# A change to a kernel

A Trainium2 kernel in Tile. Each change is traced through the code before it is run; then its result is given, and at the end why.

## The inputs

From the reference program:

~~~python
D_MODEL = 1024
BATCH = 1
SEQ = 512
DEPTH = 1
DEC_BATCH = 1
DEC_SEQ = 64
PAST_LEN = 512
CHUNK = 64
N_HEADS = 16
KV_HEADS = 4
HEAD_DIM = 64
GROUP = N_HEADS // KV_HEADS
WINDOW = 128
N_WIN_CHUNKS = WINDOW // CHUNK
BAND = WINDOW + CHUNK
CONV_W = 31
D_CONV = D_MODEL
D_FF = ((8 * D_MODEL // 3 + 255) // 256) * 256
NUM_BUCKETS = 32
MAX_DISTANCE = 128
EPS = 1e-6
NEG = -1e30
Q_W = N_HEADS * HEAD_DIM
KV_W = KV_HEADS * HEAD_DIM
IN_W = Q_W + 2 * KV_W + 2 * D_CONV + 2 * D_MODEL
kernel_name = "chunk_causal_hybrid_swa_conformer_step"
_drawn_inputs = setup_inputs
def setup_inputs(seed: int = 0) -> dict:
    key = jax.random.key(seed)
    ks = jax.random.split(key, 32)
    f32 = jnp.float32
    nrm = lambda k, s, sc: jax.random.normal(k, s, f32) * sc
    return {
        "x_prompt": nrm(ks[0], (BATCH, SEQ, D_MODEL), 1.0),
        "x_sample": nrm(ks[1], (DEC_BATCH, DEC_SEQ, D_MODEL), 1.0),
        "cache_k": nrm(ks[2], (DEPTH, DEC_BATCH, WINDOW, KV_HEADS, HEAD_DIM), 1.0),
        "cache_v": nrm(ks[3], (DEPTH, DEC_BATCH, WINDOW, KV_HEADS, HEAD_DIM), 1.0),
        "cache_conv": nrm(ks[4], (DEPTH, DEC_BATCH, CONV_W - 1, D_CONV), 0.5),
        "c_prompt": nrm(ks[5], (BATCH, D_MODEL), 1.0),
        "c_sample": nrm(ks[6], (DEC_BATCH, D_MODEL), 1.0),
        "rel_table": nrm(ks[7], (NUM_BUCKETS, N_HEADS), 0.5),
        "w_ada": nrm(ks[8], (DEPTH, D_MODEL, 6 * D_MODEL), 0.5 * D_MODEL ** -0.5),
        "b_ada": nrm(ks[9], (DEPTH, 6 * D_MODEL), 0.01),
        "norm1_g": 1.0 + nrm(ks[10], (DEPTH, D_MODEL), 0.02),
        "norm2_g": 1.0 + nrm(ks[11], (DEPTH, D_MODEL), 0.02),
        "w_in": nrm(ks[12], (DEPTH, D_MODEL, IN_W), D_MODEL ** -0.5),
        "sink": nrm(ks[13], (DEPTH, N_HEADS), 0.5),
        "w_attn_out": nrm(ks[14], (DEPTH, Q_W, D_MODEL), Q_W ** -0.5),
        "dw_w": nrm(ks[15], (DEPTH, CONV_W, D_CONV), CONV_W ** -0.5),
        "dw_b": nrm(ks[16], (DEPTH, D_CONV), 0.01),
        "conv_ln_g": 1.0 + nrm(ks[17], (DEPTH, D_CONV), 0.02),
        "conv_ln_b": nrm(ks[18], (DEPTH, D_CONV), 0.01),
        "w_conv_out": nrm(ks[19], (DEPTH, D_CONV, D_MODEL), D_CONV ** -0.5),
        "w_out": nrm(ks[20], (DEPTH, D_MODEL, D_MODEL), D_MODEL ** -0.5),
        "w_ffn_up": nrm(ks[21], (DEPTH, D_MODEL, 2 * D_FF), D_MODEL ** -0.5),
        "w_ffn_down": nrm(ks[22], (DEPTH, D_FF, D_MODEL), D_FF ** -0.5),
        "final_g": 1.0 + nrm(ks[23], (D_MODEL,), 0.02),
    }
def setup_inputs(seed=0):
    import zlib
    import numpy as np
    out = dict(_drawn_inputs(seed))
    spreads = {}
    factors = {'rel_table': 5.102,
     'b_ada': 3.868,
     'norm1_g': 2.773,
     'norm2_g': 8.0,
     'sink': 64.0,
     'dw_b': 8.0,
     'conv_ln_g': 23.231,
     'conv_ln_b': 46.683,
     'final_g': 8.078}
    for name, (base, spread) in spreads.items():
        noise = np.random.default_rng([zlib.crc32(name.encode()), seed]).standard_normal(out[name].shape)
        drawn = base * np.exp(spread * noise) if base else spread * noise
        out[name] = __import__('jax').numpy.asarray(drawn.astype(out[name].dtype))
    for name, factor in factors.items():
        out[name] = (out[name] * factor).astype(out[name].dtype)
    return out
~~~

## The kernel

This version passes the check below. Parts that the changes do not touch are left out, as marked.

~~~python
import math
from contextlib import ExitStack
import numpy as np
import concourse.bass as bass
import concourse.tile as tile
from concourse import mybir
from concourse._compat import with_exitstack
from concourse.masks import make_identity
F32 = mybir.dt.float32
BF16 = mybir.dt.bfloat16
F32R = mybir.dt.float32r
AF = mybir.ActivationFunctionType
ALU = mybir.AluOpType
PSUM = bass.MemoryType.PSUM
DRAM = bass.MemoryType.DRAM
P = 128
D = 1024
KT = D // P
NS = 64
NP = 512
NT = NS + NP
CA = 320
CB = NT - CA
HALF = ((0, CA), (CA, NT))
SEG = (((0, NS, 1), (NS, CA, 0)), ((CA, NT, 0),))
HB = NT // 2
HALF2 = ((0, HB), (HB, NT))
SEG2 = (((0, NS, 1), (NS, HB, 0)), ((HB, NT, 0),))
NCH = NT // 64
DFF = 2816
FT = DFF // P
CW = 31
HIST = CW - 1
ZW = HIST + NS + HIST + NP
YW = NT + HIST
EPS = 1e-6
WINDOW = 128
BAND = WINDOW + 64
NB_KEYS = WINDOW + NT
NBLK = NB_KEYS // 64
V_N1, V_N2, V_NF, V_LG, V_LB, V_DB, V_BA, V_DW, V_SK, V_CT = 0, 8, 16, 24, 32, 40, 48, 96, 344, 352
V_W = 368
SH1, SC1, GT1, SH2, SC2, GT2 = 0, 8, 16, 24, 32, 40
N_EARLY = 4
SIDE = 5
LOADS = (0, -1, 1, 2, 3, -2, 4, 5, 6, 7)
ROW_SH = (0, 6)
ROW_AT = 4
COL_SH = tuple(k for k in range(KT) if k not in ROW_SH)
ENG = mybir.EngineType
TAPS = (2, 1, 1)
EARLY, LESS = 8, 2
FCH = ((0, 8), (8, 16), (16, 22))
N_PRE = 8
S_ORDER = (1, 6, 2, 5, 7, 3, 4)
LO_V = ((6, 7), (6, 5, 7, 3))
H2_FROM = 3
ROWS, ROWS_AT = 6, 3
N_GLU = [("g", i) if s == 0 else ("a", i) for i in range(8) for s in range(2)]
N_P0 = [("v", 0), ("k", 0)] + [("q", i) for i in range(4)]
N_P1 = [("v", 1), ("k", 1)] + [("q", 4 + i) for i in range(4)]
N_GA = [("ga", i) for i in range(8)]
N_GB = [("gb", i) for i in range(8)]
N_IN = N_GLU + N_P0 + N_P1 + N_GB[:N_EARLY] + N_GA + N_GB[N_EARLY:]
@with_exitstack
def layer_kernel(ctx: ExitStack, tc: tile.TileContext, a):
    nc = tc.nc
    cp = ctx.enter_context(tc.tile_pool(name="cp", bufs=1))
    ps = ctx.enter_context(tc.tile_pool(name="ps", bufs=1, space=PSUM))
    dr = ctx.enter_context(tc.tile_pool(name="dr", bufs=1, space=DRAM))
    def sb(shape, tag, dt=F32, bufs=1):
        return cp.tile(shape, dt, tag=tag, name=tag, bufs=bufs)
    def bank(tag):
        return ps.tile([P, 512], F32, tag=tag, name=tag)
    def bank2(tag):
        return ps.tile([P, 2, 512], F32, tag=tag, name=tag)
    vec = sb([P, V_W], "vec")
    nc.sync.dma_start(out=vec, in_=a["vec"])
    one = sb([P, P], "one")
    nc.vector.memset(one, 1.0)
    crow = []
    for g in range(2):
        t = sb([P, D], f"kv{2 + g}")
        (nc.vector if g else nc.gpsimd).memset(t, 0.0)
        nc.sync.dma_start(out=t[0:1], in_=a["crow"][:, D * g : D * g + D])
        crow.append(t)
    ident = sb([P, P], "ident")
    make_identity(nc, ident)
    ones = sb([P, P], "ones")
    nc.vector.memset(ones, 1.0 / D)
    one1 = sb([1, P], "one1")
    nc.vector.memset(one1, 1.0)
# ... lines 93 to 97 left out
    nc.vector.memset(epsc, EPS)
    def rstd_rows(out, sqs, n, mk, whole=True):
        c = {CA: 80, CB: 128, HB: 96}[n]
        m = n // c
        st = out[:c, 504 : 504 + m]
        rs = sb([P, 4], "rs", bufs=2)[:c, :m]
        dgs = []
        def zero():
            nc.tensor.matmul(st, lhsT=one1[:, :c], rhs=zc[0:1].to_broadcast([1, m]), start=True, stop=False)
        def add(sq, last):
            for j in range(m):
                nc.tensor.matmul(
                    st[:, j : j + 1], lhsT=sq[:, j * c : j * c + c], rhs=ones[:, 0:1], start=False, stop=last and j == m - 1
                )
        def root():
            nc.scalar.activation(out=rs, in_=st, func=AF.Sqrt, bias=epsc[:c])
            nc.vector.reciprocal(out=rs, in_=rs)
            dg = mk()[:c, :n].rearrange("p (j x) -> p j x", x=c)
            dgs.append(dg)
            for j in range(m):
                if j % 2:
                    nc.scalar.activation(out=dg[:, j], in_=ident[:c, :c], func=AF.Copy, scale=rs[:, j : j + 1])
                else:
                    nc.vector.tensor_scalar(out=dg[:, j], in0=ident[:c, :c], scalar1=rs[:, j : j + 1], scalar2=None, op0=ALU.mult)
        def spread():
            for j in range(m):
                nc.tensor.matmul(out[:, j * c : j * c + c], lhsT=one[:c], rhs=dgs[0][:, j], start=True, stop=True)
            return out[:, :n]
        zero()
        if not whole:
            return add, root, spread
        for i, sq in enumerate(sqs):
            add(sq, i == len(sqs) - 1)
        root()
        return spread()
    def to_psum(cbs, g, tag):
        t = bank2(tag).rearrange("p a b -> p (a b)")
        nc.scalar.copy(out=t, in_=cbs[g])
        cbs[g] = t
    def shift_split(x, o, hi, lo, f, h):
        for s0, s1, g in SEG[h]:
            xs = x[:, s0 - o : s1 - o]
            nc.scalar.activation(out=hi[:, s0:s1], in_=xs, func=AF.Identity, bias=ada[:, f, g : g + 1])
            nc.vector.scalar_tensor_tensor(
                out=lo[:, s0:s1], in0=xs, scalar=ada[:, f, g : g + 1], in1=hi[:, s0:s1].bitcast(F32),
                op0=ALU.add, op1=ALU.subtract,
            )
    def vcol(o, i):
        return vec[:, o + i : o + i + 1]
    ada = sb([P, 48, 2], "ada")
    sc_a = sb([P, 2, KT, 2], "sc_a")
    chunks = []
    for j in range(len(N_IN)):
        chunks.append((("in", j), a["w_in"][j], KT))
    chunks += [(("ao", n), a["w_ao"][n], KT) for n in range(8)]
    chunks += [(("co", n), a["w_co"][n], KT) for n in range(8)]
    chunks += [(("wo", n), a["w_o"][n], KT) for n in range(8)]
    units = []
    for i, (key, _, nk) in enumerate(chunks):
        for k0 in range(0, nk, 4):
            units.append((i, key, k0, min(4, nk - k0), None))
    def add_chunk(key, src, nk, split=True):
        chunks.append((key, src, nk))
        if split:
            for k0 in range(0, nk, 4):
                units.append((len(chunks) - 1, key, k0, min(4, nk - k0), None))
    oldest = {}
    def add_pair(i):
        for x, kind in enumerate("gu"):
            add_chunk(("f" + kind, i), a["w_up"][2 * i + x], KT, False)
        c = len(chunks) - 1
        for m in S_ORDER:
            if i < N_PRE and m < 3:
                continue
            oldest[len(units)] = c if m == 4 else c - 1
            units.append((c, ("st", i, m), 0, 4, (c, m)))
    pre0 = len(chunks)
    for i in range(N_PRE):
        add_chunk(("pre", i), a["w_up"][2 * i], KT, False)
    first_two = [x for i in range(N_PRE + 1) for x in ((i, 1), (i - 1, 2)) if 0 <= x[0] < N_PRE]
    for i, m in first_two:
        oldest[len(units)] = pre0 + max(0, i - (m == 1))
        units.append((pre0 + i, ("st", i, m), 0, 4, (pre0 + i + 1, m)))
    for c, (f0, f1) in enumerate(FCH):
        for i in range(f0, f1):
            add_pair(i)
        for h in range(2 if c == len(FCH) - 1 else 1):
            for n in range(8):
                add_chunk(("fd", n, c, h), a["w_dn"][n][:, f0:f1], f1 - f0)
    units[: 2 * SIDE] = units[0 : 2 * SIDE : 2] + units[1 : 2 * SIDE : 2]
    last_unit = {u[1]: j for j, u in enumerate(units)}
    raws, split = {}, {}
    state = {"raw": 0, "unit": 0}
    RAW, SPL = 4, 4
    hold = {}
    def load_raw():
        i = state["raw"]
        key, src, nk = chunks[i]
        t = sb([P, KT, P], "wraw", bufs=RAW)
        nc.sync.dma_start(out=t[:, :nk], in_=src)
        raws[i] = t
        state["raw"] = i + 1
    sums = {}
    def pair_source(c, m):
        if m in (1, 2):
            return raws[c - 1][:, 4 * m - 4 : 4 * m]
        if m == 4:
            return raws[c][:, 4:8]
        g0, g1, u0, u1 = (raws[c - 1 + x // 2][:, 4 * (x % 2) : 4 * (x % 2) + 4] for x in range(4))
        def total(op, x, y):
            t = pair_sum()
            op(out=t, in0=x, in1=y)
            return t
        if m == 6:
            sums[c, 5] = total(nc.vector.tensor_add, u0, u1)
            sums[c, 6] = total(nc.vector.tensor_sub, sums[c, 5], g0)
        elif m == 7:
            sums[c, 7] = total(nc.vector.tensor_sub, g0, u0)
        elif m == 3:
            sums[c, 3] = total(nc.vector.tensor_sub, g1, sums[c, 6])
        return sums[c, m]
    n_sum = [0]
    def pair_sum():
        n_sum[0] += 1
        return ft([P, 4, P], f"wx{n_sum[0] % 4}")
    def split_unit():
        i, key, k0, n, pair = units[state["unit"]]
        while state["raw"] <= i:
            load_raw()
        src = pair_source(*pair) if pair else raws[i][:, k0 : k0 + n]
        where = hold.get((key, k0))
        if where is None:
            hi = sb([P, 4, P], "whi", F32R, bufs=SPL)[:, :n]
            lo = sb([P, 4, P], "wlo", F32R, bufs=SPL)[:, :n]
        else:
            hi, lo = where()
        nc.scalar.copy(out=hi, in_=src)
        last = key[0] == "fd" and key[2] == len(FCH) - 1
        eng = nc.vector if last or (pair and pair[1] in LO_V[key[1] >= FCH[0][1]]) else nc.gpsimd
        eng.tensor_sub(out=lo, in0=src, in1=hi.bitcast(F32))
        split[key, k0] = (hi, lo)
        state["unit"] += 1
    def weights(key, ahead=2):
        while state["unit"] <= min(len(units) - 1, last_unit[key] + ahead):
            split_unit()
        most = units[last_unit[key]][0] + 1 + RAW
        if state["unit"] < len(units):
            most = min(most, oldest.get(state["unit"], units[state["unit"]][0]) + RAW)
        while state["raw"] < min(len(chunks), most):
            load_raw()
        def w(k, whole=False):
            hi, lo = split[key, k // 4 * 4]
            return hi.rearrange("p k n -> p (k n)") if whole else (hi[:, k % 4], lo[:, k % 4])
        return w
    def mm3(out, w, k, xh, xl, first, last, again=False):
        hi, lo = w(k)
        nc.tensor.matmul(out, lhsT=hi, rhs=xh, start=first, stop=False, skip_group_check=again)
        nc.tensor.matmul(out, lhsT=hi, rhs=xl, start=False, stop=False, skip_group_check=again)
        nc.tensor.matmul(out, lhsT=lo, rhs=xh, start=False, stop=last, skip_group_check=again)
    mmtags = {"l": ["m0", "m1"], "i": 0}
    def mmbank():
        l = mmtags["l"]
        mmtags["i"] += 1
        return bank(l[mmtags["i"] % len(l)])
    def gemm(key, xs, halves=(0, 1)):
        out = []
        for h in halves:
            w = weights(key, 1 + h)
            b = mmbank()
            n = HALF[h][1] - HALF[h][0]
            for k in range(KT):
                xh, xl = xs(k, h)
                mm3(b[:, :n], w, k, xh, xl, k == 0, k == KT - 1)
            out.append(b[:, :n])
        return out
    with tc.tile_pool(name="sp", bufs=1) as sp:
        def st(shape, tag, dt=F32, bufs=1):
            return sp.tile(shape, dt, tag=tag, name=tag, bufs=bufs)
        wat = {}
        def load_wat(k):
            if k % 4 < 2:
                q = sb([P, 2, D], f"qa{2 + k % 4}")
                t = [q[:, 0], q[:, 1].rearrange("p (i n) -> p i n", n=P)]
            else:
# ... lines 282 to 289 left out
        def load_first(k0):
            for i in range(SIDE):
                nc.sync.dma_start(out=raws[i][:, k0 : k0 + 4], in_=a["w_in"][i][:, k0 : k0 + 4])
        def in_pair(tags):
            return tuple(sb([P, 4, P], t, F32R) for t in tags)
        def in_kv(j):
            t = sb([P, 2, 4, P], f"kv{j}", F32R)
            return t[:, 0], t[:, 1]
        for i in range(SIDE):
            raws[i] = sb([P, KT, P], "wraw", bufs=RAW) if i < 3 else st([P, KT, P], f"wraw{i}")
            if i < 4:
                hold[chunks[i][0], 4] = lambda i=i: in_kv(4 + i)
            else:
                hold[chunks[i][0], 0] = lambda: in_pair(("z4", "z5"))
                hold[chunks[i][0], 4] = lambda: in_pair(("z6", "z7"))
        state["raw"] = SIDE
        xt = []
        for q in range(2):
            t = sb([P, 4, NT], f"qa{q}")
            for j in range(4):
                nc.sync.dma_start(out=t[:, j], in_=a["xT"][:, 4 * q + j])
# ... lines 311 to 316 left out
        FULL = ((0, NS, 1), (NS, NT, 0))
        cdram = dr.tile([2, D], F32, tag="cdram", name="cdram")
# ... lines 319 to 328 left out
        def ada_cols(out, wt, cbt, dumps, gs=(0, 1)):
            for g in gs:
                nc.vector.scalar_tensor_tensor(
                    out=dumps[g], in0=wt, scalar=1.0, in1=cbt[g], op0=ALU.mult, op1=ALU.mult,
                    accum_out=out[:, g : g + 1],
                )
        def scales(which, src, bias, norm, k0, k1):
            for k in range(k0, k1):
                nc.vector.scalar_tensor_tensor(
                    out=sc_a[:, which, k], in0=src[:, k], scalar=bias[:, k : k + 1],
                    in1=vcol(norm, k).to_broadcast([P, 2]), op0=ALU.add, op1=ALU.mult,
                )
        def ada_col(k):
            if k in ROW_SH:
                return
            for i in range(KT):
                nc.tensor.matmul(
                    cols[:, 2 * k : 2 * k + 2], lhsT=wat[k][1][:, i], rhs=ct[:, i], start=i == 0, stop=i == KT - 1
                )
        def make_t(k):
            for s0, s1, g in FULL:
                nc.vector.scalar_tensor_tensor(
                    out=xt[k][:, s0:s1], in0=xt[k][:, s0:s1], scalar=sc_a[:, 0, k, g : g + 1],
                    in1=rstd[:, s0:s1], op0=ALU.mult, op1=ALU.mult,
                )
        def shift(k):
            f = SH1 + k
            src = cols[:, 2 * k : 2 * k + 2]
            if k in ROW_SH:
                src = ada[:, f]
                if k == 0:
                    ada_cols(src, wat[k][1], cbs, dumps)
            if k == 0:
                nc.vector.tensor_scalar_add(out=ada[:, f], in0=src, scalar1=vcol(V_BA, f))
            else:
                nc.scalar.activation(out=ada[:, f], in_=src, func=AF.Identity, bias=vcol(V_BA, f))
        def scale(k):
            if k == 0:
                nc.vector.tensor_scalar(
                    out=sc_a[:, 0, k], in0=sc1[:, k], scalar1=vcol(V_N1, k), scalar2=bsn[:, k : k + 1],
                    op0=ALU.mult, op1=ALU.add,
                )
                return
            nc.scalar.activation(
                out=sc_a[:, 0, k], in_=sc1[:, k], func=AF.Identity, scale=vcol(V_N1, k), bias=bsn[:, k : k + 1]
            )
        def row(k, g):
            if k < KT:
                ada_cols(sc1[:, k], wat[k][0], cbs, dumps, (g,))
# ... lines 378 to 394 left out
        def kpass(k, i):
            first, last = k == 0 and i == 0, k == KT - 1 and i == 2
            for h, (c0, c1) in enumerate(HALF):
                for t in range(SIDE):
                    if accs[t][h] is None:
                        continue
                    w = split[chunks[t][0], k // 4 * 4][1 if i == 1 else 0][:, k % 4]
                    x = hl[k] if i == 2 else hh[k]
                    nc.tensor.matmul(
                        accs[t][h], lhsT=w, rhs=x[:, c0:c1], start=first and h == 0, stop=last and (h == 0 or t % 2 == 1)
                    )
        with tc.manual_schedule(engines={ENG.PE, ENG.DVE, ENG.Activation, ENG.Pool}):
# ... lines 407 to 411 left out
            def broadcast(g):
                t = bank2("cva" if g else "sa")
                for j in range(2):
                    nc.tensor.matmul(
                        t[:, j], lhsT=one, rhs=crow[g][:, 512 * j : 512 * j + 512], start=True, stop=True
                    )
                nc.scalar.activation(out=cb[:, g], in_=t.rearrange("p a b -> p (a b)"), func=AF.Silu)
# ... lines 419 to 439 left out
            def keep_up(n):
                for _ in range(n):
                    nc.tensor.matmul(idle, lhsT=zr.to_broadcast([P, P]), rhs=zr.to_broadcast([P, 512]), start=True, stop=True)
            keep_up(6)
            parts_ = [rstd_rows(outs[h], None, c1 - c0, lambda h=h: sb([P, CA], f"gbr{1 - h}" if h else "lsum"), False) for h, (c0, c1) in enumerate(HALF)]
# ... lines 445 to 481 left out
    def hx(k, h):
        c0, c1 = HALF[h]
        return hh[k][:, c0:c1], hl[k][:, c0:c1]
# ... lines 485 to 492 left out
    ap_ = mid.enter_context(tc.tile_pool(name="ap", bufs=1))
    def at(shape, tag, dt=F32, bufs=1):
        return ap_.tile(shape, dt, tag=tag, name=tag, bufs=bufs)
    Z_P = 2 * HIST + NS
    sgs = {}
    def evac_g(h, b):
        c0, c1 = HALF[h]
        if h == 0:
            sgs[0] = at([P, NT], "sv")
        nc.scalar.activation(out=sgs[0][:, c0:c1], in_=b, func=AF.Sigmoid)
    def evac_a(i, h, b):
        z, s = zt[i], sgs[0]
        if h == 0:
            nc.vector.tensor_mul(out=z[:, HIST : HIST + NS], in0=b[:, :NS], in1=s[:, :NS])
            nc.vector.tensor_mul(out=z[:, Z_P : Z_P + CA - NS], in0=b[:, NS:CA], in1=s[:, NS:CA])
            nc.gpsimd.tensor_copy(out=ncv[:, i, 1], in_=z[:, NS : NS + HIST])
        else:
            nc.vector.tensor_mul(out=z[:, Z_P + CA - NS : ZW], in0=b, in1=s[:, CA:NT])
            nc.gpsimd.tensor_copy(out=ncv[:, i, 0], in_=z[:, ZW - HIST : ZW])
            if i:
                pending.append(i)
    pending, active = [], []
    cvtags = {"l": ["cva", "sa"]}
    def run_bg(n, first=None):
        for x in range(n):
            while pending and len(active) < len(cvtags["l"]):
# ... lines 519 to 534 left out
    def conv_done(i, acc):
        nc.scalar.copy(out=zt[i][:, 0:NS], in_=acc[:, 0:NS])
        nc.scalar.copy(out=zt[i][:, NS:NT], in_=acc[:, NS + HIST : YW])
        done.append(i)
        if len(done) == 2:
            ln["sum"] = sb([P, NT], "lsum")
            nc.gpsimd.tensor_add(out=ln["sum"], in0=zt[done[0]][:, :NT], in1=zt[i][:, :NT])
        elif len(done) > 2:
            nc.gpsimd.tensor_add(out=ln["sum"], in0=ln["sum"], in1=zt[i][:, :NT])
    ln = {}
    def conv_tap(i, j, tag):
        if j == 0:
            cvt[i] = bank2(tag)
        acc = cvt[i].rearrange("p a b -> p (a b)")[:, :YW]
        src = zt[i][:, j : j + YW]
        w = vcol(V_DW, i * CW + j)
        if j == 0:
            nc.vector.tensor_scalar(out=acc, in0=src, scalar1=w, scalar2=vcol(V_DB, i), op0=ALU.mult, op1=ALU.add)
        else:
            nc.vector.scalar_tensor_tensor(out=acc, in0=src, scalar=w, in1=acc, op0=ALU.mult, op1=ALU.add)
        if j == CW - 1:
            conv_done(i, acc)
    pbg = []
    def run_pbg(n):
        for _ in range(min(n, len(pbg))):
            pbg.pop(0)()
    def pool_tap(i, j):
        src = zt[i][:, j : j + YW]
# ... lines 563 to 580 left out
    rbd = dr.tile([16, 64 * 255], F32, tag="rbd", name="rbd")
# ... lines 582 to 594 left out
    def proj(kind, i, halves=(0, 1)):
        for h in halves:
            products(kind, i, h)()
# ... lines 598 to 626 left out
    def gbs(i):
        return 4 + (i // 2 + 2) % 4
# ... lines 629 to 644 left out
    def load_bias(p):
        out = []
        for u in range(2):
            t = at([P, 2, BAND], f"bias{u}", bufs=2)
            for i in range(2):
                for s in range(2):
                    hd = (2 * p + s) * 4 + 2 * u + i
                    src = rbd[hd, 63 : 63 + 254 * 64].rearrange("(q r) -> q r", r=254)[:, :BAND]
                    nc.sync.dma_start(out=t[64 * i : 64 * i + 64, s], in_=src)
            out.append(t)
        return out
# ... lines 656 to 668 left out
    def put_k(p, src, c0):
        n = src.shape[-1]
        for s in range(2):
            r = slice(64 * s, 64 * s + 64)
            dst = kh[p][r, s, c0 : c0 + n]
            nc.scalar.copy(out=dst, in_=src[r])
            nc.vector.tensor_sub(out=kl[p][r, s, c0 : c0 + n], in0=src[r], in1=dst.bitcast(F32))
    def put_v(p, src, b0, n, compact=False):
        for s in range(2):
            r = slice(64 * s, 64 * s + 64)
            x = src[r] if compact else src[r, :, 64 * s : 64 * s + 64]
            dst = vh[p][r, b0 : b0 + n, 64 * s : 64 * s + 64]
            nc.scalar.copy(out=dst, in_=x)
            nc.vector.tensor_sub(out=vl[p][r, b0 : b0 + n, 64 * s : 64 * s + 64], in0=x, in1=dst.bitcast(F32))
    def evac_kv_out(t, p, h, b):
        if h == 0:
            nc.scalar.copy(out=t[:, p, 0:64], in_=b[:, 0:64])
        else:
            nc.scalar.copy(out=t[:, p, 64:192], in_=b[:, CB - 128 : CB])
    def evac_k(p, h, b):
        put_k(p, b, WINDOW + HALF[h][0])
        evac_kv_out(ko, p, h, b)
    vds = {}
    def evac_v(p, h, b):
        if h == 0:
            vds[0] = at([P, NCH, 2, 64], "sv")
        vd = vds[0]
        c0, c1 = HALF[h][0] // 64, HALF[h][1] // 64
        nc.scalar.copy(
            out=vd[:, c0:c1],
            in_=b.rearrange("p (c t) -> p c t", t=64).unsqueeze(2).to_broadcast([P, c1 - c0, 2, 64]),
        )
        evac_kv_out(vo, p, h, b)
        for c in range(c0, c1, 4):
            late.append(lambda wait=False, c=c, n=min(4, c1 - c): turn_v(p, vd, c, n, wait))
    late = []
    def turn_v(p, vd, c, n, wait):
        t = bank("s3")
        for x in range(n):
            nc.tensor.transpose(t[:, x * P : (x + 1) * P], vd[:, c + x].rearrange("p a b -> p (a b)"), ident)
        put = lambda: put_v(p, t[:, : n * P].rearrange("p (c x) -> p c x", x=P), 2 + c, n)
        return put if wait else put()
    def evac_q(j, h, b):
        p, i = j // 4, j % 4
        c0, c1 = HALF[h]
        src = b.rearrange("p (c t) -> p c t", t=64)
        dh = qh[p][:, c0 // 64 : c1 // 64, i]
        nc.scalar.activation(out=dh, in_=src, func=AF.Copy, scale=-0.125)
        nc.vector.scalar_tensor_tensor(
            out=ql[p][:, c0 // 64 : c1 // 64, i], in0=src, scalar=-0.125, in1=dh.bitcast(F32),
            op0=ALU.mult, op1=ALU.subtract,
        )
    def chunk_range(ch):
        b0 = 0 if ch == 0 else max(3, ch)
        j0 = 0 if ch <= 0 else max(0, 3 - ch)
        return b0, j0
    biases, sps, probs, pts = {}, {}, {}, {}
    def scores(p, ch, u):
        b0, j0 = chunk_range(ch)
# ... lines 728 to 752 left out
    def normalise(p, ch, u):
        _, j0 = chunk_range(ch)
        e, den = probs[u]
        pn = at([P, 3, 2, 64], "pn", bufs=2)
        nc.vector.reciprocal(out=den, in_=den)
        for x in range(2):
            nc.gpsimd.tensor_scalar(
                out=pn[:, j0:3, x], in0=e[:, x, j0 * 64 : BAND].rearrange("p (j t) -> p j t", t=64),
                scalar1=den[:, x : x + 1], scalar2=0.0, op0=ALU.mult, op1=ALU.add,
            )
        probs[u] = pn
    def transposes(p, ch, u):
        _, j0 = chunk_range(ch)
        if u == 0:
            pts[0] = bank2("sa").rearrange("p a b -> p (a b)")[:, : 3 * 256].rearrange("p (j u x) -> p j u x", u=2, x=P)
        for j in range(j0, 3):
            nc.tensor.transpose(pts[0][:, j, u], probs[u][:, j].rearrange("p a b -> p (a b)"), ident)
    def parts(ch):
        _, j0 = chunk_range(ch)
        pt = pts[0]
        ph = at([P, 3, 2, P], "ph", F32R)
        pl = at([P, 3, 2, P], "pl", F32R)
        nc.scalar.copy(out=ph[:, j0:3], in_=pt[:, j0:3])
        nc.vector.tensor_sub(out=pl[:, j0:3], in0=pt[:, j0:3], in1=ph[:, j0:3].bitcast(F32))
        return ph, pl
    def values(p, ch, ph, pl):
        b0, j0 = chunk_range(ch)
# ... lines 780 to 787 left out
        src = o.rearrange("p (i t) -> p i t", t=64)
        nc.scalar.copy(out=qh[p][:, ch], in_=src)
# ... lines 790 to 813 left out
    with tc.manual_schedule(engines={ENG.PE, ENG.DVE, ENG.Activation, ENG.Pool}):
# ... lines 815 to 840 left out
        for i in range(N_EARLY):
            j = gbs(i)
            if i % 2 == 0:
                sigs[j] = sb([P, 2, NT], f"kv{j}")
            nc.scalar.activation(out=sigs[j][:, i % 2], in_=gbr[i][:, :NT], func=AF.Sigmoid)
        for i in range(8):
            g = sigs[i // 2][:, i % 2]
            nc.scalar.activation(out=g, in_=g, func=AF.Sigmoid)
    nc.sync.dma_start(out=a["o_k"], in_=ko)
    nc.sync.dma_start(out=a["o_v"], in_=vo)
    nc.sync.dma_start(out=a["o_conv"], in_=ncv)
    run_pbg(len(pbg))
    mid.close()
    with tc.tile_pool(name="lp", bufs=1) as lp:
        def lt(shape, tag, dt=F32, bufs=1):
            return lp.tile(shape, dt, tag=tag, name=tag, bufs=bufs)
# ... lines 857 to 861 left out
        ada_todo = []
        for j, f in enumerate([GT1 + k for k in range(8)] + [SH2 + k for k in range(8)] + [SC2 + k for k in range(8)]):
            ada_todo.append((KT + len(ROW_SH) + j, f))
        def ada_bg(wait=None):
            j, f = ada_todo.pop(0)
            t = lt([P, D], "wat2", bufs=2)
            if wait is not None:
                nc.vector.tensor_copy(out=t[:, 0:1], in_=wait[:, 0:1])
            nc.sync.dma_start(out=t, in_=a["w_ada_n"][j])
            ada_cols(ada[:, f], t, cbs, [dump2, dump2])
            nc.vector.tensor_scalar_add(out=ada[:, f], in0=ada[:, f], scalar1=vcol(V_BA, f))
        mmtags["l"] = ["m0", "m1", "s2", "s3"]
        def ln_mean():
            mu = bank2("sa")
            for h, (c0, c1) in enumerate(HALF):
                nc.tensor.matmul(mu[:, h, : c1 - c0], lhsT=ones, rhs=ln["sum"][:, c0:c1], start=True, stop=True)
            ln["mu"] = mu
        def ln_center(i):
            for h, (c0, c1) in enumerate(HALF):
                nc.vector.tensor_sub(out=zt[i][:, c0:c1], in0=zt[i][:, c0:c1], in1=ln["mu"][:, h, : c1 - c0])
            tag = {0: "lsum", 4: "gbr1", 5: "gbr2", 7: "gbr0"}.get(i)
            q = sb([P, NT], tag) if tag else lt([P, NT], "ltmp", bufs=2)
            nc.scalar.activation(out=q, in_=zt[i][:, :NT], func=AF.Square)
            if i in (0, 4):
                ln.setdefault("sq", []).append(q)
            else:
                (nc.gpsimd if i > 4 else nc.vector).tensor_add(out=ln["sq"][-1], in0=ln["sq"][-1], in1=q)
            if i == 7:
                nc.gpsimd.tensor_add(out=ln["sq"][0], in0=ln["sq"][0], in1=ln["sq"].pop())
        def ln_rstd():
            var = bank2("cva")
            ln["r"] = [
                rstd_rows(var[:, h], [t[:, c0:c1] for t in ln["sq"]], c1 - c0, lambda: lt([P, NT], "ltmp", bufs=2))
                for h, (c0, c1) in enumerate(HALF)
            ]
        ch_, cl_ = [None] * 8, [None] * 8
        def ln_out(i):
            ch_[i], cl_[i] = sb([P, NT], f"h{i}", F32R), sb([P, NT], f"h{8 + i}", F32R)
            z = zt[i][:, :NT]
            for h, (c0, c1) in enumerate(HALF):
                nc.vector.tensor_mul(out=z[:, c0:c1], in0=z[:, c0:c1], in1=ln["r"][h])
            g = lt([P, NT], "ltmp", bufs=2)
            nc.scalar.activation(out=g, in_=z, func=AF.Sigmoid, scale=vcol(V_LG, i), bias=vcol(V_LB, i))
            nc.vector.tensor_scalar(out=z, in0=z, scalar1=vcol(V_LG, i), scalar2=vcol(V_LB, i), op0=ALU.mult, op1=ALU.add)
            nc.vector.tensor_mul(out=g, in0=g, in1=z)
            nc.scalar.copy(out=ch_[i], in_=g)
            nc.vector.tensor_sub(out=cl_[i], in0=g, in1=ch_[i].bitcast(F32))
        def att(k, h):
            p, i = k // 4, k % 4
            c0, c1 = HALF[h]
            return qh[p][:, c0 // 64 : c1 // 64, i], ql[p][:, c0 // 64 : c1 // 64, i]
# ... lines 913 to 919 left out
        ln_rstd()
        to_psum(cbs, 0, "sa")
        for _ in range(ROWS):
            ada_bg()
        for n in range(8):
            b = gemm(("ao", n), att)
            g = sigs[n // 2][:, n % 2]
            for h, (c0, c1) in enumerate(HALF):
                nc.vector.tensor_mul(out=g[:, c0:c1], in0=b[h], in1=g[:, c0:c1])
            ln_out(n)
        for i in range(8):
            if len(ada_todo) > 16:
                ada_bg(zt[ROWS_AT] if i < 2 else None)
        def cx(k, h):
            c0, c1 = HALF[h]
            return ch_[k][:, c0:c1], cl_[k][:, c0:c1]
        mq = [sb([P, 4, NT], f"qa{i}", F32R) for i in range(4)]
        mh = [mq[k // 4][:, k % 4] for k in range(8)]
        ml = [mq[2 + k // 4][:, k % 4] for k in range(8)]
        def in_kv(j, part):
            if part == 0:
                kvw[j] = [sb([P, 2, 4, P], f"kv{2 * j + x}", F32R) for x in range(2)]
            return kvw[j][0][:, part], kvw[j][1][:, part]
        kvw = {}
        for j in range(4):
            for part in range(2):
                hold[("wo", 2 + j), 4 * part] = lambda j=j, part=part: in_kv(j, part)
        to_psum(cbs, 1, "cva")
        for n in range(8):
            b = gemm(("co", n), cx)
            ya = sigs[n // 2][:, n % 2]
            g = sigs[gbs(n)][:, n % 2]
            for h, (c0, c1) in enumerate(HALF):
                nc.vector.tensor_mul(out=g[:, c0:c1], in0=b[h], in1=g[:, c0:c1])
                m = lt([P, CA], "ltmp", bufs=2)
                nc.vector.tensor_add(out=m[:, : c1 - c0], in0=ya[:, c0:c1], in1=g[:, c0:c1])
                nc.scalar.copy(out=mh[n][:, c0:c1], in_=m[:, : c1 - c0])
                nc.vector.tensor_sub(out=ml[n][:, c0:c1], in0=m[:, : c1 - c0], in1=mh[n][:, c0:c1].bitcast(F32))
            for _ in range(2):
                if ada_todo:
                    ada_bg()
        scales(1, ada[:, SC2 : SC2 + 8], one[:, 0:8], V_N2, 0, 8)
    fp = ctx.enter_context(tc.tile_pool(name="fp", bufs=1))
    def ft(shape, tag, dt=F32, bufs=1):
        if tag.startswith("gbr"):
            return sb(shape, tag, dt)
        return fp.tile(shape, dt, tag=tag, name=tag, bufs=bufs)
    def tt():
        return ft([P, HB], "t", bufs=12)
    xtags = ["wx0", "wx1", "wx2", "wx3", "gbr0", "gbr1", "gbr2", "f21"]
    for j in range(2):
        for part in range(2):
            tg = xtags[4 * j + 2 * part : 4 * j + 2 * part + 2]
            hold[("wo", 6 + j), 4 * part] = lambda tg=tg: tuple(ft([P, 4, P], t, F32R) for t in tg)
    x1 = []
    for k in range(8):
        t = sb([P, NT], f"z{k}")
        nc.sync.dma_start(out=t, in_=a["xT"][:, k])
        x1.append(t)
    def mx(k, h):
        c0, c1 = HALF2[h]
        return mh[k][:, c0:c1], ml[k][:, c0:c1]
    def residual(n, h, b, kind, ssq=None):
        c0, c1 = HALF2[h]
        for s0, s1, g in SEG2[h]:
            nc.vector.scalar_tensor_tensor(
                out=x1[n][:, s0:s1], in0=b[:, s0 - c0 : s1 - c0], scalar=ada[:, kind + n, g : g + 1],
                in1=x1[n][:, s0:s1], op0=ALU.mult, op1=ALU.add,
            )
        if ssq is None:
            return
        q = sb([P, CA], ("ko", "vo")[h])[:, :HB] if n == 0 else tt()
        nc.scalar.activation(out=q, in_=x1[n][:, c0:c1], func=AF.Square)
        if n % 7 == 0:
            ssq.append(q)
        else:
            nc.gpsimd.tensor_add(out=ssq[0], in0=ssq[0], in1=q)
    def half_rstd(h, ssq, tag):
        return rstd_rows(bank(tag), ssq, HB, lambda: sb([P, CA], "lsum"))
    def product(out, w, xs, n, first=True):
        for k in range(n):
            mm3(out, w, k, *xs(k), first and k == 0, k == n - 1, not first)
    half = lambda t: (t[:, :HB], t[:, HB:])
    parts_of = {}
    for j in range(4):
        for m, i in ((1, j), (2, 4 + j), (6, 8 + j), (5, 12 + j)):
            parts_of[m, j] = half(sb([P, NT], f"h{i}", F32R))
    for x, m in enumerate((7, 3, 4)):
        for j in range(4):
            if j % 2 == 0:
                kvt = sb([P, 4, HB], f"kv{2 * x + j // 2}", F32R)
            parts_of[m, j] = (kvt[:, 2 * (j % 2)], kvt[:, 2 * (j % 2) + 1])
    n_part = [0]
    def make_parts(m, j, src):
        hi, lo = parts_of[m, j]
        nc.scalar.copy(out=hi, in_=src)
        (nc.gpsimd if m in (7, 4) else nc.vector).tensor_sub(out=lo, in0=src, in1=hi.bitcast(F32))
    def make_h2(k, h, r, x):
        c0, c1 = HALF2[h]
        for s0, s1, g in SEG2[h]:
            nc.vector.scalar_tensor_tensor(
                out=x[:, s0 - c0 : s1 - c0], in0=x1[k][:, s0:s1], scalar=sc_a[:, 1, k, g : g + 1],
                in1=r[:, s0 - c0 : s1 - c0], op0=ALU.mult, op1=ALU.mult,
            )
        for s0, s1, g in SEG2[h]:
            xs = x[:, s0 - c0 : s1 - c0]
            nc.scalar.activation(out=xs, in_=xs, func=AF.Identity, bias=ada[:, SH2 + k, g : g + 1])
    def wo(n, h):
        w = weights(("wo", n), 1 + h)
        b = mmbank()[:, :HB]
        product(b, w, lambda k: mx(k, h), KT)
        return b
    mmtags["l"] = ["m0", "m1", "s2", "s3"]
    r2, ssqs = [None, None], [[], []]
    b0 = ft([P, 8, HB], "b0")
    for n in range(8):
        residual(n, 0, wo(n, 0), GT1, ssqs[0])
    for n in range(8):
        residual(n, 1, wo(n, 1), GT1, ssqs[1])
        if n == H2_FROM - 1:
            r2[0] = half_rstd(0, ssqs[0], "cva")
        if n >= H2_FROM:
            k = n - H2_FROM
            make_h2(k, 0, r2[0], b0[:, k])
            make_parts(1 + k // 4, k % 4, b0[:, k])
    r2[1] = half_rstd(1, ssqs[1], "sa")
    for k in range(8 - H2_FROM, 8):
        make_h2(k, 0, r2[0], b0[:, k])
        make_parts(1 + k // 4, k % 4, b0[:, k])
    def st_product(out, i, m, first, ahead=2):
        product(out, weights(("st", i, m), ahead), lambda j: parts_of[m, j], 4, first)
    early = {}
    ones_ = [sb([P, 4, HB], f"kv{6 + x}") for x in range(2)]
    for i, m in first_two:
        if m == 1:
            early[i] = [bank(("m0", "m1", "s2", "s3")[i % 4])[:, :HB], ones_[i // 4][:, i % 4]]
        bk, t = early[i]
        st_product(bk, i, m, m == 1)
        if m == 1:
            nc.scalar.copy(out=t, in_=bk)
        else:
            early[i] = t, tt()
            nc.scalar.activation(out=early[i][1], in_=bk, func=AF.Silu)
    b1 = [sb([P, 8, HB], f"qa{x}") for x in (1, 3)]
    h01, h11 = (lambda j: b1[0][:, j]), (lambda j: b1[1][:, j])
    t1, t2 = (lambda j: b1[0][:, 4 + j]), (lambda j: b1[1][:, 4 + j])
    for j in range(4):
        make_h2(j, 1, r2[1], h01(j))
        make_h2(4 + j, 1, r2[1], h11(j))
        nc.vector.tensor_sub(out=t1(j), in0=h01(j), in1=b0[:, j])
        nc.vector.tensor_sub(out=t2(j), in0=h11(j), in1=t1(j))
        make_parts(6, j, t2(j))
    for j in range(4):
        make_parts(5, j, t1(j))
    for j in range(4):
        nc.vector.tensor_sub(out=h01(j), in0=h11(j), in1=h01(j))
        make_parts(7, j, h01(j))
    for j in range(4):
        make_parts(3, j, h11(j))
    for j in range(4):
        nc.vector.tensor_sub(out=t2(j), in0=b0[:, 4 + j], in1=t2(j))
        make_parts(4, j, t2(j))
    cb3 = {}
    def gate_start():
        for g in range(2):
            cb3[g] = sb([P, KT, P], "wraw", bufs=RAW).rearrange("p k n -> p (k n)")
            nc.sync.dma_start(out=cb3[g], in_=cdram[g].partition_broadcast(P))
            to_psum(cb3, g, ("cva", "sa")[g])
    dump3 = sb([P, D], "lsum", BF16)
    def gate_row(k):
        t = sb([P, KT, P], "wraw", bufs=RAW).rearrange("p k n -> p (k n)")
        nc.sync.dma_start(out=t, in_=a["w_ada_n"][KT + len(ROW_SH) + 24 + k])
        ada_cols(ada[:, GT2 + k], t, cb3, [dump3, dump3])
        nc.vector.tensor_scalar_add(out=ada[:, GT2 + k], in0=ada[:, GT2 + k], scalar1=vcol(V_BA, GT2 + k))
    acts = {}
    def up(i):
        c1, c6, c5, c7 = (bank(t)[:, :HB] for t in ("m0", "m1", "s2", "s3"))
        def six():
            st_product(c6, i, 6, True)
        if i < N_PRE:
            u, sil = early[i]
            six()
        else:
            u, sil = tt(), tt()
            st_product(c1, i, 1, True)
            nc.scalar.copy(out=u, in_=c1)
            six()
            st_product(c1, i, 2, False)
            nc.scalar.activation(out=sil, in_=c1, func=AF.Silu)
        x = i % 8
        if x % 4 == 0:
            fq[:] = [sb([P, 4, NT], f"qa{x // 4 + 2 * y}", F32R) for y in range(2)]
        acts[i] = hi, lo = fq[0][:, x % 4], fq[1][:, x % 4]
        def act(t, bk, s):
            s0, s1 = HALF2[t]
            nc.vector.tensor_mul(out=bk, in0=bk, in1=s)
            nc.scalar.copy(out=hi[:, s0:s1], in_=bk)
            nc.vector.tensor_sub(out=lo[:, s0:s1], in0=bk, in1=hi[:, s0:s1].bitcast(F32))
        nc.vector.tensor_add(out=u, in0=c6, in1=u)
        st_product(c5, i, 5, True)
        v = tt()
        nc.vector.tensor_add(out=v, in0=c5, in1=u)
        st_product(c7, i, 7, True)
        nc.vector.tensor_add(out=v, in0=c7, in1=v)
        st_product(c5, i, 3, False)
        nc.vector.tensor_add(out=c5, in0=c5, in1=u)
        nc.scalar.activation(out=c5, in_=c5, func=AF.Silu)
        st_product(c7, i, 4, False)
        act(1, c5, v)
        nc.vector.tensor_add(out=c7, in0=c7, in1=u)
        act(0, c7, sil)
    fq = [None, None]
    n_dn = [0]
    def down(out, n, c, h, k0=0, k1=None, wh=0):
        f0, f1 = FCH[c]
        k1 = f1 - f0 if k1 is None else k1
        w = weights(("fd", n, c, wh), 2)
        s0, s1 = HALF2[h]
        for k in range(k0, k1):
            hi, lo = acts[f0 + k]
            mm3(out, w, k, hi[:, s0:s1], lo[:, s0:s1], k == 0, k == f1 - f0 - 1)
    for c in range(len(FCH) - 1):
        for i in range(*FCH[c]):
            up(i)
        mmtags["i"] = 3
        if c == 0:
            yt = [ft([P, 8, HB], "b0"), *(sb([P, 4, HB], f"kv{6 + x}") for x in range(2))]
            ysum = [[yt[0][:, n] for n in range(8)], [yt[1 + n // 4][:, n % 4] for n in range(8)]]
            gate_start()
        for n in range(8):
            for h in range(2):
                b = mmbank()[:, :HB]
                down(b, n, c, h)
                if c == 0:
                    nc.scalar.copy(out=ysum[h][n], in_=b)
                else:
                    nc.vector.tensor_add(out=ysum[h][n], in0=b, in1=ysum[h][n])
                    residual(n, h, ysum[h][n], GT2)
            if c == 0:
                gate_row(n)
    c = len(FCH) - 1
    for i in range(*FCH[c]):
        up(i)
    mmtags["i"] = 3
    ssqs = [[], []]
    for n in range(8):
        b = mmbank()[:, :HB]
        down(b, n, c, 0)
        residual(n, 0, b, GT2, ssqs[0])
    rst = [rstd_rows(bank(("cva", "sa")[h]), None, HB, lambda: tt(), False) for h in range(2)]
    def stats(h, i):
        rst[h][0](ssqs[h][i], i == 1)
    for n in range(7):
        b = mmbank()[:, :HB]
        down(b, n, c, 1, wh=1)
        residual(n, 1, b, GT2, ssqs[1])
        if n == 0:
            stats(0, 0)
            stats(0, 1)
            rst[0][1]()
        if n == 1:
            r = rst[0][2]()
            for k in range(8):
                nc.vector.scalar_tensor_tensor(
                    out=x1[k][:, :HB], in0=x1[k][:, :HB], scalar=vcol(V_NF, k), in1=r, op0=ALU.mult, op1=ALU.mult,
                )
                nc.sync.dma_start(out=a["o_y"][:, k, :HB], in_=x1[k][:, :HB])
    b = mmbank()[:, :HB]
    weights(("fd", 7, c, 1))
    with tc.manual_schedule(engines={ENG.PE, ENG.DVE, ENG.Activation, ENG.Pool}):
        nc.scalar.activation(out=sb([P, 4], "rs", bufs=2)[:, 0:1], in_=ssqs[1][0][:, 0:1], func=AF.Sqrt)
        for k in range(5, 7):
            nc.scalar.activation(out=x1[k][:, HB:], in_=x1[k][:, HB:], func=AF.Copy, scale=vcol(V_NF, k))
        down(b, 7, c, 1, wh=1)
        stats(1, 0)
        residual(7, 1, b, GT2, ssqs[1])
        stats(1, 1)
        rst[1][1]()
        r = rst[1][2]()
        y = sb([P, 8, HB], "qa1")
        for k in (0, 1, 2, 3, 4, 7):
            nc.vector.scalar_tensor_tensor(
                out=y[:, k], in0=x1[k][:, HB:], scalar=vcol(V_NF, k), in1=r, op0=ALU.mult, op1=ALU.mult,
            )
            if k == 0:
                rc = tt()
                nc.scalar.copy(out=rc, in_=r)
                for j in range(5, 7):
                    nc.gpsimd.tensor_mul(out=y[:, j], in0=x1[j][:, HB:], in1=rc)
            for k0, k1 in {0: [(0, 1)], 2: [(1, 3), (5, 7)], 4: [(3, 5)], 7: [(7, 8)]}.get(k, []):
                nc.sync.dma_start(out=a["o_y"][:, k0:k1, HB:], in_=y[:, k0:k1])
def rel_buckets():
    rel = np.arange(256, dtype=np.int64) - (WINDOW + 63)
    nb, max_exact = 16, 8
    n = np.abs(rel)
    nf = np.maximum(n, 1).astype(np.float32)
    large = max_exact + (
        np.log(nf / np.float32(max_exact)) / np.float32(math.log(128 / max_exact)) * np.float32(nb - max_exact)
    ).astype(np.int32)
    large = np.minimum(large, nb - 1)
    return np.where(rel > 0, nb, 0) + np.where(n < max_exact, n, large)
def kernel(**inputs):
# ... lines 1222 to 1226 left out
    def tiles(w):
        k, n = w.shape
        return cont(w.reshape(k // P, P, n // P, P).transpose(2, 1, 0, 3))
    def cols(v):
        return v.reshape(-1, P).T
# ... lines 1232 to 1245 left out
    fts = [SC1 + k for k in range(KT)] + [SH1 + k for k in ROW_SH]
    fts += [f + k for f in (GT1, SH2, SC2, GT2) for k in range(8)]
    w_ada_n = cont(np.stack([w_ada[:, P * f : P * f + P].T for f in fts]))
    c = cat([x["c_prompt"], x["c_sample"]], axis=0)
# ... lines 1250 to 1269 left out
    ckv_tail = cat([ck[64:].reshape(64, 256), cv[64:].reshape(64, 256)], axis=1)
    onehot = (rel_buckets()[None, :] == np.arange(32)[:, None]).astype(np.float32)
    arrays = {
        "vec": vec, "crow": c.reshape(1, 2 * D), "xT": xT, "w_ada_k": w_ada_k, "w_ada_n": w_ada_n,
# ... lines 1274 to 1282 left out
    }
    nc = bacc.Bacc("TRN2", target_bir_lowering=False, num_devices=1, dynamic_dma_scratch_size=2048)
    aps = {}
    for k, v in arrays.items():
        aps[k] = nc.dram_tensor(k, v.shape, mybir.dt.from_np(v.dtype), kind="ExternalInput").ap()
    for k, s in outs.items():
        aps[k] = nc.dram_tensor(k, s, F32, kind="ExternalOutput").ap()
    with tile.TileContext(nc, schedule_with_timeline_sim=True) as tc:
        layer_kernel(tc, aps)
    r = run_bass_kernel_spmd(nc, [arrays], core_ids=[0]).results[0]
# ... lines 1293 to 1295 left out
    def kv(o, old):
        t = np.asarray(o).transpose(2, 1, 0).reshape(192, 4, 64)
        new_s = cat([old.reshape(64, 4, 64), t[:64]], axis=0)
        return cont(t[64:])[None, None], new_s[None, None]
    kp, ks = kv(r["o_k"], tail[:, :256])
    vp, vs = kv(r["o_v"], tail[:, 256:])
    return (
        cont(y[NS:])[None], cont(y[:NS])[None], kp, vp, cont(conv[0])[None, None],
        ks, vs, cont(conv[1])[None, None],
    )
~~~

## The check

Each version is built for the chip and then run in the instruction-level simulator with its race detector on. The run must end, and the outputs must be finite and agree with the reference within bounds. A version can fail by a data race, a semaphore race, a deadlock, NaN or inf, wrong values, a read of memory that it has not written, or a refusal by the build. The simulator fills memory that was never written with NaN and refuses most reads of bytes that still belong to an earlier tile. Tile gives a tile its slot at its first write; tiles of one tag take their slots in the order in which the code first writes them, while other ready work may be reordered; a deadlock over slots is found when the kernel is built. The race detector takes semaphore waits and drains, with what follows from them, as order. Queue order serves between TensorE's matmuls and transposes, except in the row-tile case below; on another engine it does not order a compute instruction's write after an earlier compute instruction's read, whatever the distance. It also counts as data races, when nothing orders them, two engines on one PSUM bank and 32-partition quadrant, reads included; two matmuls from different row tiles of one tiling mode into one bank and quadrant; and two Pool instructions in which different Q7 cores both read or both write the same 16 partitions, the cores being counted from each operand's start partition. A wait on an engine's compute instruction covers its earlier compute instructions. Most reads of SBUF or PSUM bytes last written under another tensor's name are refused, padding included.

## Change 1, to the kernel above

~~~diff
--- before.py
+++ after.py
@@ -53,7 +53,7 @@
 FCH = ((0, 8), (8, 16), (16, 22))
 N_PRE = 8
 S_ORDER = (1, 6, 2, 5, 7, 3, 4)
-LO_V = ((6, 7), (6, 5, 7, 3))
+LO_V = ((6, 7), (6, 5, 7))
 H2_FROM = 3
 ROWS, ROWS_AT = 6, 3
 N_GLU = [("g", i) if s == 0 else ("a", i) for i in range(8) for s in range(2)]
@@ -204,15 +204,15 @@
         if m == 4:
             return raws[c][:, 4:8]
         g0, g1, u0, u1 = (raws[c - 1 + x // 2][:, 4 * (x % 2) : 4 * (x % 2) + 4] for x in range(4))
-        def total(op, x, y):
-            t = pair_sum()
+        def total(op, x, y, tag=None):
+            t = bank(tag).rearrange("p (k n) -> p k n", n=P) if tag else pair_sum()
             op(out=t, in0=x, in1=y)
             return t
         if m == 6:
             sums[c, 5] = total(nc.vector.tensor_add, u0, u1)
-            sums[c, 6] = total(nc.vector.tensor_sub, sums[c, 5], g0)
+            sums[c, 6] = total(nc.vector.tensor_sub, sums[c, 5], g0, "cva")
         elif m == 7:
-            sums[c, 7] = total(nc.vector.tensor_sub, g0, u0)
+            sums[c, 7] = total(nc.vector.tensor_sub, g0, u0, "sa")
         elif m == 3:
             sums[c, 3] = total(nc.vector.tensor_sub, g1, sums[c, 6])
         return sums[c, m]
@@ -1009,18 +1009,26 @@
             if j % 2 == 0:
                 kvt = sb([P, 4, HB], f"kv{2 * x + j // 2}", F32R)
             parts_of[m, j] = (kvt[:, 2 * (j % 2)], kvt[:, 2 * (j % 2) + 1])
-    n_part = [0]
-    def make_parts(m, j, src):
+    def make_parts(m, j, src, shift=None):
         hi, lo = parts_of[m, j]
-        nc.scalar.copy(out=hi, in_=src)
-        (nc.gpsimd if m in (7, 4) else nc.vector).tensor_sub(out=lo, in0=src, in1=hi.bitcast(F32))
-    def make_h2(k, h, r, x):
+        if shift is None:
+            nc.scalar.copy(out=hi, in_=src)
+            nc.vector.tensor_sub(out=lo, in0=src, in1=hi.bitcast(F32))
+            return
+        nc.scalar.activation(out=hi, in_=src, func=AF.Identity, bias=shift)
+        nc.vector.scalar_tensor_tensor(
+            out=lo, in0=src, scalar=shift, in1=hi.bitcast(F32), op0=ALU.add, op1=ALU.subtract
+        )
+    def scale_h2(k, h, r, x):
         c0, c1 = HALF2[h]
         for s0, s1, g in SEG2[h]:
             nc.vector.scalar_tensor_tensor(
                 out=x[:, s0 - c0 : s1 - c0], in0=x1[k][:, s0:s1], scalar=sc_a[:, 1, k, g : g + 1],
                 in1=r[:, s0 - c0 : s1 - c0], op0=ALU.mult, op1=ALU.mult,
             )
+    def make_h2(k, h, r, x):
+        c0, c1 = HALF2[h]
+        scale_h2(k, h, r, x)
         for s0, s1, g in SEG2[h]:
             xs = x[:, s0 - c0 : s1 - c0]
             nc.scalar.activation(out=xs, in_=xs, func=AF.Identity, bias=ada[:, SH2 + k, g : g + 1])
@@ -1042,7 +1050,6 @@
             k = n - H2_FROM
             make_h2(k, 0, r2[0], b0[:, k])
             make_parts(1 + k // 4, k % 4, b0[:, k])
-    r2[1] = half_rstd(1, ssqs[1], "sa")
     for k in range(8 - H2_FROM, 8):
         make_h2(k, 0, r2[0], b0[:, k])
         make_parts(1 + k // 4, k % 4, b0[:, k])
@@ -1050,35 +1057,51 @@
         product(out, weights(("st", i, m), ahead), lambda j: parts_of[m, j], 4, first)
     early = {}
     ones_ = [sb([P, 4, HB], f"kv{6 + x}") for x in range(2)]
-    for i, m in first_two:
-        if m == 1:
-            early[i] = [bank(("m0", "m1", "s2", "s3")[i % 4])[:, :HB], ones_[i // 4][:, i % 4]]
-        bk, t = early[i]
-        st_product(bk, i, m, m == 1)
-        if m == 1:
-            nc.scalar.copy(out=t, in_=bk)
-        else:
-            early[i] = t, tt()
-            nc.scalar.activation(out=early[i][1], in_=bk, func=AF.Silu)
-    b1 = [sb([P, 8, HB], f"qa{x}") for x in (1, 3)]
-    h01, h11 = (lambda j: b1[0][:, j]), (lambda j: b1[1][:, j])
-    t1, t2 = (lambda j: b1[0][:, 4 + j]), (lambda j: b1[1][:, 4 + j])
-    for j in range(4):
-        make_h2(j, 1, r2[1], h01(j))
-        make_h2(4 + j, 1, r2[1], h11(j))
-        nc.vector.tensor_sub(out=t1(j), in0=h01(j), in1=b0[:, j])
-        nc.vector.tensor_sub(out=t2(j), in0=h11(j), in1=t1(j))
-        make_parts(6, j, t2(j))
-    for j in range(4):
-        make_parts(5, j, t1(j))
-    for j in range(4):
-        nc.vector.tensor_sub(out=h01(j), in0=h11(j), in1=h01(j))
-        make_parts(7, j, h01(j))
-    for j in range(4):
-        make_parts(3, j, h11(j))
-    for j in range(4):
-        nc.vector.tensor_sub(out=t2(j), in0=b0[:, 4 + j], in1=t2(j))
-        make_parts(4, j, t2(j))
+    def early_products(todo):
+        for i, m in todo:
+            if m == 1:
+                early[i] = [bank(("m0", "m1", "s2", "s3")[i % 4])[:, :HB], ones_[i // 4][:, i % 4]]
+            bk, t = early[i]
+            st_product(bk, i, m, m == 1)
+            if m == 1:
+                nc.scalar.copy(out=t, in_=bk)
+            else:
+                early[i] = t, tt()
+                nc.scalar.activation(out=early[i][1], in_=bk, func=AF.Silu)
+    x01, x11 = (sb([P, 4, HB], f"qa{x}") for x in (1, 3))
+    sh2 = lambda k: ada[:, SH2 + k, 0:1]
+    dsh = sb([P, 4], "rs", bufs=2)
+    nc.vector.tensor_sub(out=dsh, in0=ada[:, SH2 + 4 : SH2 + 8, 0], in1=ada[:, SH2 : SH2 + 4, 0])
+    with tc.manual_schedule(engines={ENG.PE}):
+        add, root, spread = rstd_rows(bank("sa"), None, HB, lambda: sb([P, CA], "lsum"), False)
+        early_products(first_two[:1])
+        for x, sq in enumerate(ssqs[1]):
+            add(sq, x == len(ssqs[1]) - 1)
+        root()
+        early_products(first_two[1:2])
+        r = spread()
+        for j in range(4):
+            scale_h2(j, 1, r, x01[:, j])
+            scale_h2(4 + j, 1, r, x11[:, j])
+        for j in range(4):
+            tj = bank2(("cva", "sa")[j % 2])
+            t1, t2 = tj[:, 0, :HB], tj[:, 1, :HB]
+            nc.vector.scalar_tensor_tensor(
+                out=t1, in0=x01[:, j], scalar=sh2(j), in1=b0[:, j], op0=ALU.add, op1=ALU.subtract
+            )
+            nc.vector.scalar_tensor_tensor(
+                out=t2, in0=x11[:, j], scalar=sh2(4 + j), in1=t1, op0=ALU.add, op1=ALU.subtract
+            )
+            make_parts(6, j, t2)
+            make_parts(5, j, t1)
+            nc.vector.tensor_sub(out=t2, in0=b0[:, 4 + j], in1=t2)
+            nc.vector.scalar_tensor_tensor(
+                out=t1, in0=x11[:, j], scalar=dsh[:, j : j + 1], in1=x01[:, j], op0=ALU.add, op1=ALU.subtract
+            )
+            make_parts(7, j, t1)
+            make_parts(3, j, x11[:, j], sh2(4 + j))
+            make_parts(4, j, t2)
+        early_products(first_two[2:])
     cb3 = {}
     def gate_start():
         for g in range(2):
@@ -1147,6 +1170,8 @@
             ysum = [[yt[0][:, n] for n in range(8)], [yt[1 + n // 4][:, n % 4] for n in range(8)]]
             gate_start()
         for n in range(8):
+            if c == 0:
+                gate_row(n)
             for h in range(2):
                 b = mmbank()[:, :HB]
                 down(b, n, c, h)
@@ -1155,8 +1180,6 @@
                 else:
                     nc.vector.tensor_add(out=ysum[h][n], in0=b, in1=ysum[h][n])
                     residual(n, h, ysum[h][n], GT2)
-            if c == 0:
-                gate_row(n)
     c = len(FCH) - 1
     for i in range(*FCH[c]):
         up(i)
~~~

### Trace

1. Hunks in order.
- `LO_V`: m=3, i>=8, moves its `lo` subtraction from VectorE to GpSimd.
- `total`: `sums[c,6]` goes to PSUM tag `cva`, `sums[c,7]` to `sa`; `wx` keeps sums 5 and 3.
- `make_parts`: always VectorE, optional `shift`; `scale_h2` is split off; `n_part` is dropped.
- `r2[1] = half_rstd(1, ...)` is removed.
- Early products, the rstd of half 1 and parts 3 to 7 are rewritten in a PE-only `manual_schedule`: tags `qa1`, `qa3`, `rs` (`dsh`), PSUM `cva`, `sa`.
- `gate_row(n)` moves ahead of `down`.

2. Does GpSimd meet a PSUM operand? The Trainium skill, "PSUM — Partial Sum Buffer", states that GpSimd has no PSUM access and that a VectorE instruction takes at most one tensor input from PSUM. In `split_unit`, `pair[1] in LO_V[...]` holds for 6 and 7 in both tuples, so both PSUM sources go to `nc.vector`. For m=3 the source is `total(nc.vector.tensor_sub, g1, sums[c, 6])` without a tag, so GpSimd reads a `wx` tile in SBUF. That subtraction has one PSUM input, `sums[c,6]`. Each `lo` has `src` in PSUM and `hi` in SBUF. All PSUM writes are F32, 4 x 128 x 4 = 2048 bytes, one bank.

3. Operands in the j loop. `t1` comes from `x01` and `b0`, both SBUF. `t2` comes from `x11` and `t1`, one PSUM input. `tensor_sub(out=t2, in0=b0[:, 4 + j], in1=t2)` has one. `make_parts` no longer names GpSimd, so parts 7 and 4, now read from PSUM, are legal. All SBUF inputs start at partition 0. PSUM stays at m0, m1, s2, s3 plus two 2-bank tags: 8 banks.

4. Values. Old: t1 = h01 - b0[j], t2 = h11 - t1, part 7 = h11 - h01, part 3 = h11, part 4 = b0[4+j] - t2, with h = x + shift. `SEG2[1]` is `(HB, NT, 0)`, so g=0 matches `ada[:, SH2 + k, 0:1]`. New: t1 = (x01 + sh(j)) - b0[j]; t2 = (x11 + sh(4+j)) - t1; part 7 = (x11 + dsh[j]) - x01 with dsh[j] = sh(4+j) - sh(j); part 3 = x11 + sh(4+j). Parts 6 and 5 are traced before `t2` and `t1` are overwritten; parts 7 and 4 after. All five agree up to fp32 rounding.

5. Who writes what the new reads see? `ada_todo` has 24 rows: 6 by `ROWS`, 2 until 16 remain, 16 in the `co` loop; the SH2 rows 24 to 31 are all written before `dsh`. `b0[:, 0..7]` is written for k=0..4 in the `wo` loop and k=5..7 after it. `ssqs[1]` holds the squares of n=0 (summed through n=6) and n=7; `add(sq, x == 1)` closes the group. `r2[1]` and `n_part` have no remaining printed reader.

6. Slots of `cva` and `sa` (bufs=1) in the early block.
- `sa`: rstd bank, first written by `zero()`; its last readers are the eight `scale_h2` calls, all traced before `tj` of j=1.
- `cva`: `r2[0]`, last read by `make_h2(7, 0, ...)`, then `tj` j=0, j=2. `sa` takes j=1, j=3.
- Lookahead: `first_two` is (0,1), (1,1), (0,2), (2,1), ..., (7,1), (6,2), (7,2). `first_two[:1]` and `[1:2]` split up to (0,2) and (2,1), which read raws only. Unit (0,6) is first split by (6,2), inside `first_two[2:]`, after the j loop. Its `cva` tile waits only on the ACT and DVE readers of `tj` j=2, which need no later PE work.

7. PE order in the block: `zero`, product (0,1) in m0, `add`, product (1,1) in m1, `spread`, the rest. (0,1) and (1,1) need `parts_of[1]` and their own splits, none of which depend on `r`. The products use other banks, so their `start=True` leaves the bits of `sa` alone between `zero` and `add`. `spread` clears them only after `root` has read `st`. `x01` and `x11` wait for `mq[1]` and `mq[3]`, freed by the `wo` matmuls traced earlier. No cycle appears.

8. Tag `rs`, bufs=2: the tile of `half_rstd(0)` is freed by its `root`; `dsh` takes one slot until j=3 and the new `rs` takes the other. The later `rs` tiles come in the final section, long after.

9. Steady state per pair, units 1, 6, 2, 5, 7, 3, 4. `sums[c,6]` is last read at unit 3, before the next pair's unit 6. `sums[c,7]` is read only by its own split. `wx` now turns twice per pair (pair 0: wx1, wx2; pair 1: wx3, wx0), so reuse distance doubles.

10. Does `cb3` collide with the sums? `gate_start` follows `up(7)`, where (7,3) and (7,7) are already split, and holds `cva` and `sa` until `gate_row(7)`. Each `fd` chunk of c=0 has two units. At n=6 the lookahead of 2 reaches only `fd` 7. At n=7 it reaches (8,1) and (8,6), which writes a new `cva` tile. `gate_row(7)` is now traced before that `down`, and needs only a `wraw` slot, so the wait resolves. Unit (8,7) takes `sa` in `up(8)`. At c=1, n=7 unit (16,6) finds `cva` free. The final `rst` banks follow `up(21)`, whose sums are consumed.

11. `wraw` (4 slots) for the moved row. After `up(7)`, with its `fu` chunk at index c, `most` = min(c+5, c+6): raws are loaded to `fd` 3, `fd` 0 is split, three stay unsplit. The fourth slot serves `cb3[0]`, `cb3[1]` and row 0 in turn, each freed by its ACT copy or DVE read. After `weights(fd 0)`: `fd` 2, 3, 4 unsplit, one slot for row 1. Before row 7: `fd` 7 is split, `most` = `fd` 6 + 5 leaves `fg` 8, `fu` 8 and `fg` 9 live, one slot free. `ada[GT2]` is first read at c=1.

12. Races on PSUM. ACT and DVE both read `t1`, `t2` and the two sums. The same skill page states that two engines on one bank and quadrant collide even for reads. Each pair lies within one pool tile, `tj = bank2(...)` or `bank(tag)`, and Tile serialises same-bank accesses of two engines within a tensor; `t1` and `t2` are separate banks. The DVE overwrites of `t2` and `t1` after ACT and DVE reads are write-after-read dependencies on a tracked tile, for which Tile emits the semaphores. The removed blocks held no hand-written waits. The deciding lines are printed; the left-out parts are not relied on.

13. Weighing. No illegal operand, unwritten read, value change or slot cycle was found. The riskiest new access is the `cva` write of `sums[c,6]` for pair 8 while `cb3[0]` holds that tag; `if c == 0: gate_row(n)` ahead of `down` closes it. Second is the ACT/DVE sharing of `tj`, closed by its being one tile. What remains is the scheduler's handling of the PE-only block. The version is expected to pass.

Verdict before the run: it passes the check (chance of passing: 82 in 100).

### Result

The version passed the check. It also gave the right result on a Trainium2 chip.

## Why change 1 passed

A near version deadlocked:

~~~text
DeadlockException: Deadlock detected!
Tile sa_8553 (needed by I-8554, InstTensorTensor from kernel.py::209) is waiting for a slot of tag 'sa' (without tag= or offset=, a tile's tag is its name) of pool 'ps' (bufs=1); all of that tag's slots are held by sa_7972.
Tile cva_8450 (needed by I-8451, InstTensorTensor from kernel.py::209) is waiting for a slot of tag 'cva' (without tag= or offset=, a tile's tag is its name) of pool 'ps' (bufs=1); all of that tag's slots are held by cva_7968.
[cut]
~~~

From that version to this one:

~~~diff
--- before.py
+++ after.py
@@ -1171,4 +1171,6 @@
             gate_start()
         for n in range(8):
+            if c == 0:
+                gate_row(n)
             for h in range(2):
                 b = mmbank()[:, :HB]
@@ -1179,6 +1181,4 @@
                     nc.vector.tensor_add(out=ysum[h][n], in0=b, in1=ysum[h][n])
                     residual(n, h, ysum[h][n], GT2)
-            if c == 0:
-                gate_row(n)
     c = len(FCH) - 1
     for i in range(*FCH[c]):
~~~

The weakest place is the end of the `c == 0` down loop. `gate_start` puts `cb3` in PSUM tags `cva` and `sa` (bufs=1), held until `gate_row(7)` has read them. The change moves `sums[c, 6]` and `sums[c, 7]` onto those tags; the earlier kernel kept them in `wx` tiles, so a late `gate_row` was harmless.

At n=7, `weights(("fd", n, c, wh), 2)` splits units (8,1) and (8,6), and `most` = `fd` 7 + 5 adds `fu` 9 to the loaded `fg` 8, `fu` 8 and `fg` 9, so that these fill all four `wraw` slots. In the near version the `wraw` tile of `gate_row(7)` came after these. `fg` 8 and `fu` 8 are released only after the sums of (8,6) and (8,7), which wait for `cva` and `sa`, which wait for row 7. The message shows those waits: `cva_8450` behind `cva_7968` and `sa_8553` behind `sa_7972`, both tensor-tensor instructions in `total`. The holders fit the `cb3` tiles, the last on each tag before the sums of pair 8; the printed part of the message does not show the `wraw` link, which follows from the code.

With `if c == 0: gate_row(n)` ahead of `down`, row 7 comes when only `fg` 8, `fu` 8 and `fg` 9 are unsplit. It gets the fourth slot and frees both tags. The deciding rule is the check's: tiles of one tag are first written in code order, each needing a free slot.

The trace in hindsight. Steps 10 and 11 decided it. Step 10 found the `cva` write of unit (8,6) against `cb3[0]`; step 11 counted three live `wraw` tiles before row 7 (`most` = `fd` 6 + 5), which recounts correctly. Step 13 named the line whose place after `down` deadlocked the near version. The trace did not spell out that the old order fills all four slots with `fu` 9.

The result settles the open doubt on the PE-only `manual_schedule` block, and the race detector raised nothing on the shared `tj` banks. Step 3's count of 8 banks covers printed tags only; step 12 rested on Tile's same-bank serialising, not on a printed line.

To carry over. When a change moves temporaries onto a single-slot tag that a long-lived tile holds, find the holder's last reader and list every slot that reader needs. Run the prefetch lookahead by hand at the loop's last trip to see that those slots are not all filled by tiles whose release waits on the same tag.
